# A change to a kernel

A Trainium2 kernel in raw Bass. Each change is traced through the code before it is run; then its result is given, and at the end why.

## The inputs

From the reference program:

~~~python
D_MODEL = 1024
BATCH = 1
SEQ = 256
DEPTH = 2
HEAD_DIM = 64
FOX_HEADS = 8
SB_HEADS = 8
DIFF_HEADS = 4
DIFF_VDIM = 2 * HEAD_DIM
FOX_WIDTH = FOX_HEADS * HEAD_DIM
SB_WIDTH = SB_HEADS * HEAD_DIM
DIFF_QK_WIDTH = DIFF_HEADS * 2 * HEAD_DIM
DIFF_V_WIDTH = DIFF_HEADS * DIFF_VDIM
BRANCH_WIDTH = 512
N_BRANCHES = 3
Q_BLOCK = 128
FFN_DIM = 3584
N_EXPERTS = 8
TOP_K = 2
RMS_EPS = 1e-6
ALIBI_MAX_BIAS = 8.0
N_DENSE = (DEPTH + 1) // 2
N_MOE = DEPTH // 2
SPLIT_SIZES = (FOX_WIDTH, FOX_WIDTH, FOX_WIDTH, FOX_HEADS,
               SB_WIDTH, SB_WIDTH, SB_WIDTH,
               DIFF_QK_WIDTH, DIFF_QK_WIDTH, DIFF_V_WIDTH,
               N_BRANCHES * D_MODEL)
IN_DIM = sum(SPLIT_SIZES)
kernel_name = 'hybrid_fox_stickbreak_diffattn_moe_block'
_drawn_inputs = setup_inputs
def setup_inputs(seed: int = 0) -> dict:
    key = jax.random.key(seed)
    ks = jax.random.split(key, 20)
    f32 = jnp.float32
    def nrm(k, shape, s):
        return jax.random.normal(k, shape, f32) * s
    return {
        'x': nrm(ks[0], (BATCH, SEQ, D_MODEL), 1.0),
        'c': nrm(ks[1], (BATCH, D_MODEL), 1.0),
        'w_ada': nrm(ks[2], (DEPTH, 2, D_MODEL, 3 * D_MODEL), D_MODEL ** -0.5),
        'b_ada': nrm(ks[3], (DEPTH, 2, 3 * D_MODEL), 0.01),
        'norm_g': 1.0 + nrm(ks[4], (DEPTH, 4, D_MODEL), 0.02),
        'w_in': nrm(ks[5], (DEPTH, D_MODEL, IN_DIM), D_MODEL ** -0.5),
        'fox_f_bias': 2.0 + nrm(ks[6], (DEPTH, FOX_HEADS), 0.5),
        'diff_lambda': nrm(ks[7], (DEPTH, 4, HEAD_DIM), 0.1),
        'diff_subln_g': 1.0 + nrm(ks[8], (DEPTH, DIFF_VDIM), 0.02),
        'w_branch': nrm(ks[9], (DEPTH, N_BRANCHES, BRANCH_WIDTH, D_MODEL), BRANCH_WIDTH ** -0.5),
        'w_out': nrm(ks[10], (DEPTH, D_MODEL, D_MODEL), D_MODEL ** -0.5),
        'ffn_w_gate': nrm(ks[11], (N_DENSE, D_MODEL, FFN_DIM), D_MODEL ** -0.5),
        'ffn_w_up': nrm(ks[12], (N_DENSE, D_MODEL, FFN_DIM), D_MODEL ** -0.5),
        'ffn_w_down': nrm(ks[13], (N_DENSE, FFN_DIM, D_MODEL), FFN_DIM ** -0.5),
        'moe_router': nrm(ks[14], (N_MOE, D_MODEL, N_EXPERTS), D_MODEL ** -0.5),
        'moe_w_gate': nrm(ks[15], (N_MOE, N_EXPERTS, D_MODEL, FFN_DIM), D_MODEL ** -0.5),
        'moe_w_up': nrm(ks[16], (N_MOE, N_EXPERTS, D_MODEL, FFN_DIM), D_MODEL ** -0.5),
        'moe_w_down': nrm(ks[17], (N_MOE, N_EXPERTS, FFN_DIM, D_MODEL), FFN_DIM ** -0.5),
    }
def setup_inputs(seed=0):
    import zlib
    import numpy as np
    out = dict(_drawn_inputs(seed))
    spreads = {}
    factors = {}
    for name, (base, spread) in spreads.items():
        noise = np.random.default_rng([zlib.crc32(name.encode()), seed]).standard_normal(out[name].shape)
        drawn = base * np.exp(spread * noise) if base else spread * noise
        out[name] = __import__('jax').numpy.asarray(drawn.astype(out[name].dtype))
    for name, factor in factors.items():
        out[name] = (out[name] * factor).astype(out[name].dtype)
    return out
~~~

## The kernel

This version passes the check below. Parts that the changes do not touch are left out, as marked.

~~~python
import math
from contextlib import ExitStack
import concourse.bass as bass
from concourse import mybir
F32 = mybir.dt.float32
F32R = mybir.dt.float32r
I32 = mybir.dt.int32
ACT = mybir.ActivationFunctionType
ALU = mybir.AluOpType
AX = mybir.AxisListType
P = 128
D = 1024
SEQ = 256
TILES = SEQ // P
# ... lines 15 to 17 left out
FFN = 3584
NB = 512
UC = 2
FB = FFN // NB
HALF = D // NB
# ... lines 23 to 43 left out
FT = 4
# ... lines 45 to 76 left out
def mixer_events(layer):
# ... lines 78 to 86 left out
    for pair, at in enumerate(PAIR_AT):
        ev.append((at, "pair", 2 * pair))
    for k, at in enumerate(SCORE_AT):
# ... lines 90 to 96 left out
    for n in range(3):
        for c in range(HALF):
            ev.append((JOB_END[layer][9 + 4 * n + 2 * c], "gates", n, c))
# ... lines 100 to 103 left out
    order = {"evac": 0, "gates": 0, "merge": 0, "values": 2, "probsT": 3, "oT": 4, "pair": 6, "scores": 6}
# ... lines 105 to 115 left out
MIX_PIECES = 4 * KC
FFN_PIECES = 2 * KC
# ... lines 118 to 121 left out
def build(nc, x, c, w_ada, b_ada, norm_g, w_in, fox_f_bias, diff_lambda, diff_subln_g, w_branch,
# ... lines 123 to 125 left out
    with ctx:
# ... lines 127 to 132 left out
        def sem(name):
            return ctx.enter_context(nc.semaphore(name))
# ... lines 135 to 167 left out
        zero_r = sb("zero_r", [P, NB], F32R)
# ... lines 169 to 220 left out
        aT_hi = sb("aT_hi", [P, 4, SEQ], F32R, into=ffn_stack)
        aT_lo = sb("aT_lo", [P, 4, SEQ], F32R, into=ffn_stack)
# ... lines 223 to 249 left out
        x_kept = h[:, 0].rearrange("p (a n) -> p a n", a=HALF)
# ... lines 251 to 256 left out
        ps = ctx.enter_context(nc.psum_tensor("ps", [P, 8, NB], F32))
# ... lines 258 to 262 left out
        hi_ready, lo_ready, unit_used = sem("hi_ready"), sem("lo_ready"), sem("unit_used")
# ... lines 264 to 281 left out
        gates_blank = sem("gates_blank")
        scores_done, max_ready, exp_done, comb_done = (
            sem("scores_done"), sem("max_ready"), sem("exp_done"), sem("comb_done"))
        soft_ready, loga_ready = sem("soft_ready"), sem("loga_ready")
        t_filled, t_half, t_read = sem("t_filled"), sem("t_half"), sem("t_read")
        values_done, o_half, o_ready = sem("values_done"), sem("o_half"), sem("o_ready")
        probs_scaled = sem("probs_scaled")
        mT_filled, mT_half, mT_ready = sem("mT_filled"), sem("mT_half"), sem("mT_ready")
        lam_a, lam_b = sem("lam_a"), sem("lam_b")
# ... lines 291 to 296 stand in the diff
        sum_hi, sum_lo, rows_final = sem("sum_hi"), sem("sum_lo"), sem("rows_final")
        weighted = sem("weighted")
        block_done, block_squared = sem("block_done"), sem("block_squared")
        rows_zeroed, rows_spread, xrow_landed = sem("rows_zeroed"), sem("rows_spread"), sem("xrow_landed")
        row_ready, xT_filled = sem("row_ready"), sem("xT_filled")
        back_landed = [sem(f"back_landed{t}") for t in range(TILES)]
        wr_ready = sem("wr_ready")
        router_done, wdiff_ready, wexp_ready, sel_ready = (
            sem("router_done"), sem("wdiff_ready"), sem("wexp_ready"), sem("sel_ready"))
# ... lines 306 to 319 left out
        PIECE0 = [0, MIX_PIECES, MIX_PIECES + FFN_PIECES]
        BIAS0 = [2, 6, 8]
# ... lines 322 to 324 left out
        def place(u):
            const, step = u
            return step * STEP_UNITS + const
        def raw_slot(u):
            return u[0] % RAW, raw[:, u[0] % RAW]
        def landings(u):
            const, step = u
            return step * (16 * STEP_UNITS // RAW) + 16 * (const // RAW + 1)
# ... lines 333 to 336 left out
        def w_slot(u):
            const, step = u
            for first in FIRST:
                if not isinstance(step, int):
                    break
                if place(u) in first:
                    return spare_hi[:, place(u) - first[0]], spare_lo[:, place(u) - first[0]]
            return w_hi[:, const % SPLIT], w_lo[:, const % SPLIT]
        def slot_free(u):
            const, step = u
            at = place(u)
            if isinstance(step, int):
# ... lines 349 to 365 left out
        def moe_steps(f, pas):
            return pas * FT + (FB + f)
# ... lines 368 to 385 left out
        def half_rows(tile, n0=0):
            return tile.rearrange("p (a n) -> p a n", a=HALF)
# ... lines 388 to 402 left out
        def turned_pair(s, t, b):
            bank = ([[6, 7, 0, 2], [1, 3, 6, 7]] if s == 1 else [[4, 5, 6, 7], [2, 3, 4, 5]])[t][b]
            return ps[:, bank, 0:SEQ].rearrange("p (c k) -> p c k", k=P)
# ... lines 406 to 420 left out
        def gathered_x(bank, k):
            return ps[:, bank + k // 4, (k % 4) * P:(k % 4 + 1) * P]
# ... lines 423 to 430 left out
        def by_chunk(tile):
            return tile.rearrange("p (a c) k -> p a (c k)", a=HALF)
        def by_tile(hT, c0=0, nc_=KC):
            return hT[:, c0:c0 + nc_, :].rearrange("p c (t k) -> p t c k", t=TILES)
# ... lines 435 to 444 left out
        def _(sp):
            def load_unit(u, src):
                s, slot = raw_slot(u)
                if not (isinstance(u[1], int) and place(u) < RAW):
                    sp.wait_ge(lo_ready, place(u) - RAW + 1)
                sp.dma_start(slot, src).then_inc(raw_landed[s], 16)
            def load_piece(p, s, part, c0):
                if not (isinstance(p[1], int) and p[0] + p[1] < ADA):
                    sp.wait_ge(ada_used, p[1] + (p[0] - ADA + 1))
                w = ada_rows(s)
                row = w[c0] if isinstance(c0, int) else w[bass.ds(c0, 1)].rearrange("o p n -> p (o n)")
# ... lines 456 to 471 left out
            def mixer(layer):
                p = 0
                for i in range(MIX_UNITS):
# ... lines 475 to 489 left out
                    while p < MIX_PIECES and PIECE_AT[p] + PIECE_LEAD <= i:
                        s, part = ADA_MIX[layer][p // KC]
                        if p % KC == 0:
                            load_bias(BIAS0[2 * layer] + p // KC, s, part)
                        load_piece((PIECE0[2 * layer] + p, 0), s, part, p % KC)
# ... lines 495 to 504 left out
            def ffn(u0, w_gate, w_up, w_down):
                def wide(at, step, w, cols):
                    for k in range(4):
                        load_unit((u0 + at + k, step), chunks(w)[:, UC * k:UC * (k + 1), cols])
                def down(at, step, f):
                    rows = w_down.rearrange("(f r) n -> f r n", r=NB)
                    rows = rows[f] if isinstance(f, int) else rows[bass.ds(f, 1)].rearrange("o r n -> (o r) n")
                    for k in range(4):
                        load_unit((u0 + at + k, step), chunks(rows)[
                            :, UC * (k % 2):UC * (k % 2 + 1), NB * (k // 2):NB * (k // 2 + 1)])
# ... lines 515 to 522 left out
                with sp.Fori(1, FB - 1) as f:
# ... lines 524 to 526 left out
                    down(16, f - 1, f - 1)
                    wide(8, f, w_gate, bass.ds(f * NB + NB, NB))
                for part in range(2):
                    load_piece((PIECE0[1] + 2 + part, (FB - 2) * 2), 2, part, FB - 1)
                wide(12, FB - 2, w_up, slice((FB - 1) * NB, FB * NB))
                down(16, FB - 2, FB - 2)
                for part in range(2):
                    load_piece((PIECE0[1] + 14 + part, 0), 2, part, KC - 1)
                down(PASS_UNITS - 4, 0, FB - 1)
            def expert(w, e):
                return w[0, e] if isinstance(e, int) else w[0][bass.ds(e, 1)].rearrange("o k n -> (o k) n")
            def block_of(rows, b):
                rows = rows.rearrange("(b p) n -> b p n", p=P)
                return rows[b] if isinstance(b, int) else rows[bass.ds(b, 1)].rearrange("o p n -> (o p) n")
# ... lines 541 to 549 left out
            def moe(pas, e, begun=0):
                first = isinstance(pas, int) and pas == 0
# ... lines 552 to 596 left out
            with sp.Fori(1, NE) as e:
# ... lines 598 to 677 left out
        def _(pe):
            mm = nc.tensor.matmul
            def unit(u, banks, stationary, c0, opens, closes, between=None):
                whi, wlo = w_slot(u)
                pe.wait_ge(lo_ready, place(u) + 1)
                for t, bank in enumerate(banks):
                    if t and between is not None:
                        between()
                    for k in range(UC):
                        hi, lo = stationary(t, c0 + k)
                        mm(bank, hi, whi[:, k], start=opens and k == 0, stop=False)
                        mm(bank, hi, wlo[:, k], start=False, stop=False)
                        last = mm(bank, lo, whi[:, k], start=False, stop=closes and k == UC - 1)
                return last.then_inc(unit_used, 1)
            def turned_unit(u, banks, c0, opens, closes, between):
                whi, wlo = w_slot(u)
                pe.wait_ge(lo_ready, place(u) + 1)
                for b, bank in enumerate(banks):
                    if b:
                        between()
                    for k in range(UC):
                        for half in range(2):
                            cols = slice((2 * b + half) * P, (2 * b + half + 1) * P)
                            o = bank[:, half * SEQ:(half + 1) * SEQ]
# ... lines 702 to 706 left out
                last.then_inc(unit_used, 1)
            def tile_unit(u, t, bank, stationary, c0, opens, closes, sums=None):
                whi, wlo = w_slot(u)
                if t == 0:
                    pe.wait_ge(lo_ready, place(u) + 1)
                for k in range(UC):
                    hi, lo = stationary(t, c0 + k)
                    mm(bank, hi, whi[:, k], start=opens and k == 0, stop=False)
                    if sums is not None:
                        column_sum(2, sums, ada_rows_summed, 1 - sums, (4 * k,))
                    mm(bank, hi, wlo[:, k], start=False, stop=False)
                    if sums is not None:
                        column_sum(2, sums, ada_rows_summed, 1 - sums, (4 * k + 1,))
                    last = mm(bank, lo, whi[:, k], start=False, stop=closes and k == UC - 1)
                    if sums is not None:
                        summed_to = column_sum(2, sums, ada_rows_summed, 1 - sums, (4 * k + 2, 4 * k + 3))
                        if k == UC - 1:
                            summed_to.then_inc(mod_summed, 1)
                if t == TILES - 1:
                    last.then_inc(unit_used, 1)
                return last
            def last_units(s, units):
                for t in range(TILES):
                    for n, (u, banks, stationary, c0, closes) in enumerate(units):
# ... lines 731 to 736 stand in the diff
            def first_units(s, units):
                turn_tile(s, 0)
                on_zeros(5 if s == 1 else 2, 4)
                for t in range(TILES):
                    for n, (u, banks, stationary, c0) in enumerate(units):
                        if t == 0 and n == 2:
                            turn_tile(s, 1)
                        pe.wait_ge(hT_ready, pairs_left(s, t) + n + 1)
                        tile_unit(u, t, banks[t], stationary, c0, n == 0, n == 3)
# ... lines 746 to 753 left out
            def bcast_sum(r, bank):
                for c in range(HALF):
                    last = mm(ps[:, bank + c], ones[:], ada_sum[:, r, c * NB:(c + 1) * NB], start=True, stop=True)
# ... lines 757 to 782 left out
            def summing_unit(u, banks, c0, closes):
                n = KC - 1
                whi, wlo = w_slot(u)
                pe.wait_ge(lo_ready, place(u) + 1)
# ... lines 787 to 789 left out
                for b, bank in enumerate(banks):
                    for k in range(UC):
                        for half in range(2):
                            cols = slice((2 * b + half) * P, (2 * b + half + 1) * P)
                            o = bank[:, half * SEQ:(half + 1) * SEQ]
# ... lines 795 to 808 left out
                last.then_inc(unit_used, 1)
            def first_unit(u, banks, c0):
                opens, pairs = c0 == 0, c0 // UC + 1
                whi, wlo = w_slot(u)
                def add(stationary, w, opens=False):
                    for t, bank in enumerate(banks):
                        for k in range(UC):
                            last = mm(bank, stationary[:, c0 + k, t * P:(t + 1) * P], w[:, k],
# ... lines 817 to 819 left out
                pe.wait_ge(hi_ready, place(u) + 1)
                add(hT_hi, whi, opens)
                pe.wait_ge(lo_ready, place(u) + 1)
                add(hT_hi, wlo)
                pe.wait_ge(hT_ready, pairs)
                add(hT_lo, whi).then_inc(unit_used, 1)
# ... lines 826 to 831 left out
            def on_zeros(bank, n):
                for _ in range(n):
                    mm(ps[:, bank], zero_r[:, 0:P], zero_r[:], start=True, stop=True)
# ... lines 835 to 852 left out
            def mixer(layer):
# ... lines 854 to 1008 left out
                if layer:
                    banks = [ps[:, pair(0)], ps[:, pair(0) + 1]]
                    first_units(2, [((MIX_AT[1] + i, 0), banks, of(hT_hi, hT_lo), c0)
                                    for i, (_, c0, _, _) in enumerate(units[:4])])
                for i, (j, c0, opens, closes) in enumerate(units):
# ... lines 1014 to 1043 left out
                    sta = of(oT_hi[:, n % 2], oT_lo[:, n % 2]) if kind == "br" else of(hT_hi, hT_lo)
# ... lines 1045 to 1057 left out
                    else:
                        unit((MIX_AT[layer] + i, 0), banks, sta, c0, opens, closes, half_way)
                    while ev and ev[0][0] == i:
                        event(ev.pop(0))
            def ffn(u0):
                tiles = range(TILES)
                gates = [ps[:, 4 + t] for t in tiles]
                ups = [ps[:, 6 + t] for t in tiles]
                downs = [[ps[:, 2 * c + t] for t in tiles] for c in range(HALF)]
                sta = of(hT_hi, hT_lo)
                act_sta = of(aT_hi, aT_lo)
# ... lines 1069 to 1077 stand in the diff
                    for t in tiles:
                        for k in range(4):
# ... lines 1080 to 1101 stand in the diff
                pe.wait_ge(xrow_landed, pas * 16 + 16)
                for k in range(KC):
                    last = nc.tensor.transpose(ps[:, 2 + k // 4, (k % 4) * P:(k % 4 + 1) * P],
                                               xrow[:, k * P:(k + 1) * P], ident[:])
                last.then_inc(xT_filled, 1)
            def moe(pas, last_one=False):
                def group(kind, f, units=range(4)):
                    banks = {"g": [4] if f == FT - 1 else [4, 5], "u": [5] if f == FT - 1 else [6, 7], "d": [0, 1]}[kind]
                    for k in units:
# ... lines 1111 to 1115 left out
                        for b, bank in enumerate(banks):
                            for c in range(n):
# ... lines 1118 to 1126 left out
                                mm(ps[:, bank], hi, whi[:, at], start=opens, stop=False)
                                mm(ps[:, bank], hi, wlo[:, at], start=False, stop=False)
                                last = mm(ps[:, bank], lo, whi[:, at], start=False, stop=closes)
                            if closes and kind == "d" and b == 0:
                                last.then_inc(first_closed, 1)
                        last.then_inc(unit_used, 1)
                def turn(f):
                    pe.wait_ge(act_done, moe_steps(f, pas) + 1)
                    n, bank = (4, 5) if f == FT - 1 else (8, 6)
                    for k in range(n):
                        last = nc.tensor.transpose(ps[:, bank + k // 4, (k % 4) * P:(k % 4 + 1) * P],
                                                   e_act[:, k * P:(k + 1) * P], ident[:])
                    last.then_inc(aT_filled, 1)
                if isinstance(pas, int):
# ... lines 1141 to 1148 left out
                for f in (1, 2):
                    pe.wait_ge(silu_done, moe_steps(f, pas))
                    group("g", f, (0, 1))
                    turn(f - 1)
                    group("g", f, (2, 3))
                    pe.wait_ge(aT_ready, moe_steps(f, pas))
                    group("u", f)
                    if f == 1:
                        if isinstance(pas, int):
# ... lines 1158 to 1161 left out
                    if f == 2 and isinstance(pas, int):
                        turn_own()
                pe.wait_ge(silu_done, moe_steps(3, pas))
                group("g", 3, (0, 1))
                turn(2)
                group("g", 3, (2, 3))
                group("u", 3)
                if isinstance(pas, int):
# ... lines 1170 to 1172 left out
                pe.wait_ge(aT_ready, moe_steps(3, pas))
                group("d", 2, (0, 1))
                turn(3)
                group("d", 2, (2, 3))
                pe.wait_ge(aT_ready, moe_steps(4, pas))
# ... lines 1178 to 1185 left out
            def add_last():
                for t in range(TILES):
                    pe.wait_ge(sum_lo, t + 1)
                    for b in range(HALF):
# ... lines 1190 to 1192 left out
                    for b in range(HALF):
# ... lines 1194 to 1255 left out
            with pe.Fori(1, final) as pas:
# ... lines 1257 to 1260 left out
        def _(act):
            own = Own(act, act_own)
            go = nc.scalar.activation
            def split(u):
                const, step = u
                act.wait_ge(raw_landed[raw_slot(u)[0]], landings(u))
                if not isinstance(step, int) or slot_free(u):
                    act.wait_ge(unit_used, slot_free(u))
                go(w_slot(u)[0], raw_slot(u)[1], ACT.Copy).then_inc(hi_ready, 1)
# ... lines 1270 to 1278 left out
            def square_block(s, t, i):
                if t:
                    act.wait_ge(unit_used, y_units(s, i))
# ... lines 1282 to 1302 left out
            def fill_pair(s, t, b):
# ... lines 1304 to 1313 left out
                go(by_tile(hT_hi, UC * b, UC)[:, t], xg_full[:, UC * b:UC * b + UC], ACT.Copy).then_inc(hT_half, 1)
            def raw_high(t, half):
                act.wait_ge(hT_filled, raw_left(t, half) + 1)
                go(by_tile(hT_hi, 4 * half, 4)[:, t], raw_x(t, half), ACT.Copy).then_inc(hT_half, 1)
# ... lines 1318 to 1342 left out
            def last_result(final):
                act.wait_ge(first_closed, final + 1)
                go(w_hi_more[:, 0, WIDE:WIDE + NB], ps[:, 0], ACT.Copy, scale=own_weight[:, 0:1]).then_inc(last_hi, 1)
                act.wait_ge(unit_used, final * MOE_UNITS + (MOE_UNITS + FFN_AT[1]))
                go(w_hi_more[:, 0, WIDE + NB:2 * WIDE], ps[:, 1], ACT.Copy, scale=own_weight[:, 0:1]
                   ).then_inc(last_hi, 1)
            def last_close():
                for t in range(TILES):
                    for b in range(HALF):
# ... lines 1352 to 1363 left out
            def first_norm(half):
# ... lines 1365 to 1381 left out
                go(hT_hi[:, UC * b:UC * b + UC], full[:, 1], ACT.Copy).then_inc(hT_half, 1)
            def keep_x(half):
                act.wait_ge(hT_filled, 2 * half + 2)
                go(x_kept if half else mod_gate.rearrange("p (b n) -> p b n", n=NB), ps[:, 4 + 2 * half:6 + 2 * half],
                   ACT.Copy).then_inc(x_saved, 1)
            def first_block(i):
                act.wait_ge(moe_landed[i], moe_landings(i, 0))
                go(moe_w(i)[0], moe_raw(i), ACT.Copy).then_inc(hi_ready, 1)
            def mixer(layer):
                heads0, uses0 = NH * layer, NT * layer
                base = MIX_AT[layer]
                def job_wait(j):
                    act.wait_ge(unit_used, base + JOB_END[layer][j] + 1)
                def event(e):
                    what = e[1]
                    if what == "wff":
                        act.wait_ge(small_landed, 64 * (layer + 1))
                        go(wff_split[:, :, 0], wff[:], ACT.Copy).then_inc(wff_half, 1)
                    elif what == "ff":
                        act.wait_ge(t_filled, uses0 + T_AT[e[1:]] + 1)
                        act.wait_ge(gates_blank, layer + 1)
                        go(cumT[0:16, :], psT[0:16, 0:SEQ], ACT.Copy).then_inc(t_read, 1)
                    elif what == "consts":
                        act.wait_ge(mixconst_ready, layer + 1)
                        for hd in range(4):
                            go(head_dist(hd), distf[:], ACT.Copy, scale=2.0 ** (-2 * (hd + 1)))
                        go(mask_r[:], maskf[:], ACT.Copy).then_inc(mask_ready, 1)
# ... lines 1409 to 1416 left out
                    elif what == "cumT":
                        act.wait_ge(t_filled, uses0 + T_AT[e[1:]] + 1)
                        go(cumT[:], psT[:, 0:SEQ], ACT.Copy).then_inc(t_read, 1)
                    elif what == "evac":
# ... lines 1421 to 1424 left out
                        if kind == "v":
                            if n == DIFF:
                                act.wait_ge(values_done, heads0 + 8)
                            go(values_in[:, n % 2], src, ACT.Copy).then_inc(job_read, 1)
                        else:
                            go(qkT[:, n % 2, "qk".index(kind)].rearrange("p (a c) k -> p a (c k)", a=2), src, ACT.Copy,
# ... lines 1431 to 1459 left out
                    elif what == "probsT":
                        k = e[2]
                        act.wait_ge(t_filled, uses0 + T_AT[e[1:]] + 1)
                        go(probsT[:, k % 2], psT[:, 0:3 * P], ACT.Copy).then_inc(t_read, 1)
                    elif what == "values" and HEADS[e[2]][0] != DIFF and e[2] % 2:
                        n, hd = HEADS[e[2]]
                        act.wait_ge(values_done, heads0 + e[2] + 1)
                        go(oT_hi[:, n, hd // 2], turned_values(e[2]), ACT.Copy).then_inc(o_half, 1)
                    elif what == "oT":
                        act.wait_ge(t_filled, uses0 + T_AT[e[1:]] + 1)
                        go(by_tile(oT_hi[:, 0], 0, 4)[:, e[2]], psT.rearrange("p (c k) -> p c k", k=P), ACT.Copy
# ... lines 1471 to 1475 left out
                    elif what == "gates":
# ... lines 1477 to 1482 left out
                    elif what == "mergedT":
                        half = e[2]
                        act.wait_ge(mT_filled, 2 * layer + half + 1)
                        dst = by_tile(hT_hi, 4 * half, 4)
                        for t in range(TILES):
                            last = go(dst[:, t], ps[:, 4 + 2 * half + t].rearrange("p (c k) -> p c k", k=P), ACT.Copy)
                        last.then_inc(mT_half, 1)
                limit = base + MIX_UNITS
                for e in EVENTS[layer]:
                    split_to(min(base + int(e[0]) + 1 + AHEAD, limit))
                    event(e)
                split_to(limit)
            def ffn(u0):
# ... lines 1496 to 1502 stand in the diff
                    act.wait_ge(aT_filled, f + 1)
                    for t in range(TILES):
                        last = go(by_tile(aT_hi, 0, 4)[:, t], ups[:, t].rearrange("p (c k) -> p c k", k=P), ACT.Copy)
                    last.then_inc(aT_half, 1)
# ... lines 1507 to 1522 stand in the diff
                def splits(lo, hi):
                    for i in range(lo, hi):
                        act.wait_ge(moe_landed[i % MOE_RAW], moe_landings(i, pas))
                        if not (first and i < SPLIT):
                            act.wait_ge(unit_used, moe_place(i, pas) - SPLIT + 1)
                        if i < AHEAD:
                            go(moe_w(i)[0][:, 0:WIDE], moe_raw(i)[:, 0:WIDE], ACT.Copy).then_inc(hi_begun, 1)
                            go(moe_w(i)[0][:, WIDE:UNIT], moe_raw(i)[:, WIDE:UNIT], ACT.Copy).then_inc(hi_ready, 1)
                        else:
                            go(moe_w(i)[0], moe_raw(i), ACT.Copy).then_inc(hi_ready, 1)
                def silu(f):
                    act.wait_ge(unit_used, moe_place(MOE_AT["g", f] + 4, pas))
                    act.wait_ge(act_done, moe_steps(f, pas))
                    n = 1 if f == FT - 1 else 2
                    go(half_rows(e_gate)[:, 0:n], ps[:, 4:4 + n], ACT.Silu).then_inc(silu_done, 1)
                def turned(f):
                    act.wait_ge(aT_filled, moe_steps(f, pas) + 1)
                    if f == FT - 1:
                        go(eT_hi_end.rearrange("p c k -> p (c k)"), ps[:, 5], ACT.Copy).then_inc(aT_half, 1)
                    else:
                        go(by_chunk(eT_hi), ps[:, 6:8], ACT.Copy).then_inc(aT_half, 1)
# ... lines 1544 to 1547 left out
                def weigh(t):
                    act.wait_ge(back_landed[t], 32)
                    go(y_rows[:, 0, t], y_rows[:, 0, t], ACT.Copy, scale=rs[:, 7, t:t + 1]).then_inc(weighted, 1)
                def sum_split(t):
                    act.wait_ge(summed, t + 1)
                    go(hi_wide[:, t, WIDE:2 * WIDE], y_rows[:, 0, t], ACT.Copy).then_inc(sum_hi, 1)
# ... lines 1554 to 1560 left out
                silu(0)
                splits(8, 13)
                turned(0)
                splits(13, 16)
                silu(1)
                splits(16, 25)
                turned(1)
# ... lines 1568 to 1571 left out
                silu(2)
                splits(28, 37)
                turned(2)
                splits(37, 40)
                silu(3)
                if last_one:
# ... lines 1578 to 1580 left out
                    turned(3)
# ... lines 1582 to 1592 left out
                turned(3)
# ... lines 1594 to 1596 left out
                go(xg_hi[:], xg_full, ACT.Copy).then_inc(xg_half, 1)
                splits(46, 48)
            def result(n):
                act.wait_ge(unit_used, n * MOE_UNITS + FFN_AT[1])
                act.wait_ge(out_free, n)
                go(half_rows(e_out), ps[:, 0:2], ACT.Copy).then_inc(out_copied, 1)
# ... lines 1603 to 1605 left out
            go(ident_r[:], ident[:], ACT.Copy)
            use_exp_ln()
            for t in range(TILES):
                square_rows(0, t)
                act.wait_ge(rstd_ready, t + 1)
                go(diag[:, t], ident[:], ACT.Copy, scale=stat[:, 14 + t:15 + t]).then_inc(diag_ready, 1)
# ... lines 1612 to 1628 left out
            for t in range(TILES):
                go(h[:, t], xs[:, t], ACT.Copy, scale=stat[:, 14 + t:15 + t]).then_inc(xhat_ready, 1)
# ... lines 1631 to 1634 left out
            for half in range(2):
# ... lines 1636 to 1642 left out
                go(by_chunk(xg_hi)[:, half], by_chunk(xg_full)[:, half], ACT.Copy).then_inc(xg_half, 1)
# ... lines 1644 to 1648 left out
            with act.Fori(1, final) as pas:
# ... lines 1650 to 1655 left out
        def _(dve):
# ... lines 1657 to 1660 left out
            def split(u):
                dve.wait_ge(hi_ready, place(u) + 1)
                whi, wlo = w_slot(u)
                tt(wlo, raw_slot(u)[1], whi.bitcast(F32), ALU.subtract).then_inc(lo_ready, 1)
# ... lines 1665 to 1669 left out
            def piece(p, s, part, c0, bias=None):
                dve.wait_ge(ada_landed[p[0] % ADA], p[1] * (16 // ADA) + 16 * (p[0] // ADA + 1))
                if not (isinstance(p[1], int) and p[0] == 0):
                    dve.wait_ge(ada_used, p[1] + p[0])
                total = ada_sum[:, region(s, part)]
                if bias is not None:
                    dve.wait_ge(bias_landed, 16 * (bias + 1))
                w = ada_piece[:, p[0] % ADA]
                col = c_silu[:, c0:c0 + 1] if isinstance(c0, int) else c_cur[:, 0:1]
                ins = stt(total, w, col, total if bias is None else ada_bias[:], ALU.mult, ALU.add)
                ins.then_inc(ada_used, 1)
                if bias is not None:
                    dve.wait_ge(ada_used, p[0] + 1)
                    dve.sem_inc(bias_used, 1)
            def gate(s):
                bank = gate_bank(s)
                dve.wait_ge(sums_bcast, 1 + s)
                dve.wait_ge(gpost_landed, 16 * (s + 1))
                tt(half_rows(mod_gate), ps[:, bank:bank + 2], half_rows(g_post), ALU.mult).then_inc(gate_ready, 1)
# ... lines 1689 to 1715 left out
            def low_pair(s, t, b):
                dve.wait_ge(hT_half, pairs_left(s, t) + b + 1)
                tt(by_tile(hT_lo, UC * b, UC)[:, t], xg_full[:, UC * b:UC * b + UC],
                   by_tile(hT_hi, UC * b, UC)[:, t].bitcast(F32), ALU.subtract).then_inc(hT_ready, 1)
# ... lines 1720 to 1729 left out
            def raw_low(t, half):
                dve.wait_ge(hT_half, raw_left(t, half) + 1)
                tt(by_tile(hT_lo, 4 * half, 4)[:, t], raw_x(t, half), by_tile(hT_hi, 4 * half, 4)[:, t].bitcast(F32),
                   ALU.subtract).then_inc(hT_ready, 1)
# ... lines 1734 to 1769 left out
            def last_close():
# ... lines 1771 to 1774 left out
                for t in range(TILES):
                    for b in range(HALF):
# ... lines 1777 to 1790 left out
            def first_scale(half):
                for pair_ in range(2):
                    b = 2 * half + pair_
                    blocks = slice(UC * b, UC * b + UC)
                    bank = ps[:, first_bank(half, pair_)]
                    dve.wait_ge(mod_summed if half else first_summed, pair_ + 1)
                    own(stt(mod_col[:, 0, blocks], bank[:, blocks], 1.0, g_col[:, blocks, 0], ALU.add, ALU.mult))
                    copy(mod_col[:, 1, blocks], bank[:, KC + UC * b:KC + UC * b + UC]
                         ).then_inc(scale_ready if half else first_scaled, 1)
            def first_norm(half):
# ... lines 1801 to 1805 left out
                for b in (2 * half, 2 * half + 1):
# ... lines 1807 to 1809 left out
                    tt(hT_lo[:, UC * b:UC * b + UC], full[:, b % 2], hT_hi[:, UC * b:UC * b + UC].bitcast(F32),
                       ALU.subtract).then_inc(hT_ready, 1)
            def modulated(out, rows, k):
                return ts(out, rows, mod_col[:, 0, k:k + 1], mod_col[:, 1, k:k + 1], ALU.mult, ALU.add)
            def mixer(layer):
                heads0, uses0 = NH * layer, NT * layer
                base = MIX_AT[layer]
                def event(e):
                    what = e[1]
                    if what == "wff":
                        dve.wait_ge(wff_half, layer + 1)
                        tt(wff_split[:, :, 1], wff[:], wff_split[:, :, 0].bitcast(F32), ALU.subtract
# ... lines 1822 to 1828 left out
                    elif what == "lam":
# ... lines 1830 to 1834 left out
                        stt(fgate[:, 3], fgate[:, 0], 0.0, fgate[:, 2], ALU.min, ALU.subtract).then_inc(logf_ready, 1)
                    elif what == "cum":
# ... lines 1837 to 1839 left out
                        own(tt(cum_split[:, :, 8:16], src, cum_split[:, :, 0:8].bitcast(F32), ALU.subtract))
# ... lines 1841 to 1844 left out
                    elif what == "lam2":
                        dve.wait_ge(lam_b, layer + 1)
                        own(tt(lam[:, 4:5], lam[:, 3:4], lam[:, 2:3], ALU.subtract))
                        own(ts(lam[:, 5:6], lam[:, 4:5], -lam_init[layer], None, ALU.add))
                        own(ts(subln[:], subln[:], 1.0 - lam_init[layer], None, ALU.mult))
                    elif what == "scores":
                        k = e[2]
                        branch = HEADS[k][0]
                        if branch == SB:
# ... lines 1854 to 1861 left out
                            tt(soft[:, k % 2], z, tail[:], ALU.subtract).then_inc(loga_ready, 1)
# ... lines 1863 to 1908 left out
                    elif what == "values" and e[2] % 2:
                        n, hd = HEADS[e[2]]
                        dve.wait_ge(o_half, 8 * layer + (e[2] + 1) // 2)
                        tt(oT_lo[:, n, hd // 2], turned_values(e[2]), oT_hi[:, n, hd // 2].bitcast(F32), ALU.subtract
# ... lines 1913 to 1923 left out
                    elif what == "oT":
                        dve.wait_ge(t_half, 2 * layer + e[2] + 1)
                        tt(by_tile(oT_lo[:, 0], 0, 4)[:, e[2]], psT.rearrange("p (c k) -> p c k", k=P),
                           by_tile(oT_hi[:, 0], 0, 4)[:, e[2]].bitcast(F32), ALU.subtract).then_inc(t_read, 1)
                    elif what == "merge":
# ... lines 1929 to 1931 left out
                        dve.wait_ge(unit_used, base + JOB_END[layer][j] + 1)
# ... lines 1933 to 1945 left out
                    elif what == "mergedT":
                        half = e[2]
                        dve.wait_ge(mT_half, 2 * layer + half + 1)
                        for t in range(TILES):
                            last = tt(by_tile(hT_lo, 4 * half, 4)[:, t],
                                      ps[:, 4 + 2 * half + t].rearrange("p (c k) -> p c k", k=P),
                                      by_tile(hT_hi, 4 * half, 4)[:, t].bitcast(F32), ALU.subtract)
# ... lines 1953 to 1955 left out
                for i in range(MIX_UNITS):
# ... lines 1957 to 1960 left out
                    while p < MIX_PIECES and PIECE_AT[p] <= i:
                        s, part = ADA_MIX[layer][p // KC]
                        piece((PIECE0[2 * layer] + p, 0), s, part, p % KC,
                              BIAS0[2 * layer] + p // KC if p % KC == 0 else None)
                        p += 1
            def ffn(u0):
                ups = ps[:, 6:8]
                def splits(at, step, k):
                    for i in range(k):
                        split((u0 + at + i, step))
                def product(f, at, step):
                    dve.wait_ge(silu_done, f + 1)
                    dve.wait_ge(unit_used, place((u0 + at, step)))
                    tt(act_s[:], gate_s[:], ups, ALU.mult).then_inc(act_done, 1)
                def turned(f):
                    dve.wait_ge(aT_half, f + 1)
                    for t in range(TILES):
# ... lines 1978 to 1990 stand in the diff
                    copy(c_cur[:], c_silu[:, bass.ds(f, 1)]).then_inc(ccur_ready, 1)
                    dve.wait_ge(ccur_ready, f)
                    for part in range(2):
# ... lines 1994 to 2001 stand in the diff
                    piece((PIECE0[1] + 14 + part, 0), 2, part, KC - 1)
            def moe_split(i, pas):
                whi, wlo = moe_w(i)
                if not isinstance(pas, int) and i < AHEAD:
                    for half, begun in enumerate((hi_begun, hi_ready)):
                        cols = slice(half * WIDE, (half + 1) * WIDE)
                        dve.wait_ge(begun, moe_place(i, pas) + 1 if half else AHEAD * pas + i + 1)
                        last = tt(wlo[:, cols], moe_raw(i)[:, cols], whi[:, cols].bitcast(F32), ALU.subtract)
                    last.then_inc(lo_ready, 1)
                    return
                dve.wait_ge(hi_ready, moe_place(i, pas) + 1)
                tt(wlo, moe_raw(i), whi.bitcast(F32), ALU.subtract).then_inc(lo_ready, 1)
            def moe(pas, last_one=False):
                def splits(lo, hi):
                    for i in range(lo, hi):
                        moe_split(i, pas)
# ... lines 2018 to 2021 left out
                def sum_rest(t):
                    dve.wait_ge(sum_hi, t + 1)
                    tt(lo_wide[:, t, WIDE:2 * WIDE], y_rows[:, 0, t], hi_wide[:, t, WIDE:2 * WIDE].bitcast(F32),
                       ALU.subtract).then_inc(sum_lo, 1)
                def product(f):
                    dve.wait_ge(silu_done, moe_steps(f, pas) + 1)
                    dve.wait_ge(unit_used, moe_place(MOE_AT["u", f] + 4, pas))
                    n, bank = (1, 5) if f == FT - 1 else (2, 6)
                    tt(half_rows(e_act)[:, 0:n], half_rows(e_gate)[:, 0:n], ps[:, bank:bank + n], ALU.mult
                       ).then_inc(act_done, 1)
                def turned(f):
                    dve.wait_ge(aT_half, moe_steps(f, pas) + 1)
                    if f == FT - 1:
                        ins = tt(eT_lo_end.rearrange("p c k -> p (c k)"), ps[:, 5],
                                 eT_hi_end.rearrange("p c k -> p (c k)").bitcast(F32), ALU.subtract)
                    else:
                        ins = tt(by_chunk(eT_lo), ps[:, 6:8], by_chunk(eT_hi).bitcast(F32), ALU.subtract)
                    ins.then_inc(aT_ready, 1)
                if isinstance(pas, int):
# ... lines 2041 to 2043 left out
                    product(0)
                    rows_of_slots()
                else:
                    splits(0, 11)
                    product(0)
                splits(11, 13)
                turned(0)
                splits(13, 19)
                product(1)
                splits(19, 25)
                turned(1)
                if isinstance(pas, int):
                    pick_own()
                splits(25, 31)
                product(2)
                splits(31, 37)
                if isinstance(pas, int):
                    keep_own()
                turned(2)
                splits(37, 43)
                product(3)
                if last_one:
                    splits(43, 45)
                    add_weighted(0)
                    turned(3)
# ... lines 2069 to 2076 left out
                turned(3)
                splits(45, 47)
                dve.wait_ge(xg_half, pas + 3)
                tt(xg_lo[:], xg_full, xg_hi[:].bitcast(F32), ALU.subtract).then_inc(xg_ready, 1)
# ... lines 2081 to 2086 left out
            def pick_own():
                own(ts(expert_f[:, 8:9], expert_f[:, MAX_OVER:MAX_OVER + 1], float(P), -float(P), ALU.mult, ALU.add))
                own(ts(row_own[:], row_f[:], expert_f[:, 8:9], None, ALU.subtract))
# ... lines 2090 to 2099 left out
            def routing():
# ... lines 2101 to 2116 left out
                tt(rs[:, 4], rs[:, 2], rs[:, 0], ALU.subtract).then_inc(wdiff_ready, 1)
# ... lines 2118 to 2125 left out
            def first_split(half):
# ... lines 2127 to 2130 left out
                return tt(wlo[:, cols], moe_raw(0)[:, cols], whi[:, cols].bitcast(F32), ALU.subtract)
            def gathered_low(half):
                dve.wait_ge(xg_half, half + 1)
                tt(by_chunk(xg_lo)[:, half], by_chunk(xg_full)[:, half], by_chunk(xg_hi)[:, half].bitcast(F32),
                   ALU.subtract).then_inc(xg_ready, 1)
# ... lines 2136 to 2143 left out
            def second_passes():
                own(nc.vector.tensor_tensor_scan(rt[:, 11, 0], rt[:, 10, 0], zero_r[:, 0:NE].bitcast(F32), 0.0,
# ... lines 2146 to 2154 left out
            def rows_of_slots():
# ... lines 2156 to 2160 left out
                own(stt(jump, rt[:, 11, 0], float(P), base, ALU.mult, ALU.subtract))
# ... lines 2162 to 2168 left out
            def last_result():
                for b in range(HALF):
                    cols = slice(WIDE + b * NB, WIDE + (b + 1) * NB)
                    dve.wait_ge(last_hi, b + 1)
                    stt(w_lo_more[:, 0, cols], ps[:, b], own_weight[:, 0:1], w_hi_more[:, 0, cols].bitcast(F32),
                        ALU.mult, ALU.subtract).then_inc(last_lo, 1)
            own(nc.vector.memset(g_post[:], 0.0))
            own(nc.vector.memset(g_pre[:], 0.0))
            own(nc.vector.memset(zero_r[:].bitcast(F32), 0.0))
# ... lines 2178 to 2247 left out
~~~

## The check

Each version is built for the chip and then run in the instruction-level simulator with its race detector on. The run must end, and the outputs must be finite and agree with the reference within bounds. A version can fail by a data race, a semaphore race, a deadlock, NaN or inf, wrong values, a read of memory that it has not written, or a refusal by the build. The simulator fills memory that was never written with NaN and refuses most reads of bytes that still belong to an earlier tile.

## Change 1, to the kernel above

~~~diff
--- before.py
+++ after.py
@@ -291,6 +291,7 @@
         dsum_ready, drstd_ready, dscaled = sem("dsum_ready"), sem("drstd_ready"), sem("dscaled")
         silu_done, act_done, ccur_ready = sem("silu_done"), sem("act_done"), sem("ccur_ready")
         aT_filled, aT_half, aT_ready = sem("aT_filled"), sem("aT_half"), sem("aT_ready")
+        end_half, end_ready = sem("end_half"), sem("end_ready")
         out_copied, out_stored, out_free = sem("out_copied"), sem("out_stored"), sem("out_free")
         own_picked, own_turned, own_kept = sem("own_picked"), sem("own_turned"), sem("own_kept")
         first_closed, last_hi, last_lo = sem("first_closed"), sem("last_hi"), sem("last_lo")
@@ -731,6 +732,8 @@
                         sums = n if s == 1 and t == 1 and n < 2 else None
                         if sums is not None:
                             pe.wait_ge(ada_used, MOD_PIECES[2][sums])
+                        if s == 1 and t == 0 and n < 2:
+                            pe.wait_ge((end_ready, aT_ready)[n], (1, FB)[n])
                         last = tile_unit(u, t, banks[t], stationary, c0, False, closes, sums)
                         if closes and t == 0:
                             last.then_inc(y_done, 1)
@@ -1069,9 +1072,11 @@
                 def wide(at, step, banks, units=range(4)):
                     for k in units:
                         unit((u0 + at + k, step), banks, sta, UC * k, k == 0, k == 3)
-                def down(at, step):
+                def down(at, step, last_turn=None):
                     for c in range(HALF):
                         for k in range(2):
+                            if last_turn is not None and (c, k) == (HALF - 1, 1):
+                                turn(last_turn)
                             unit((u0 + at + 2 * c + k, step), downs[c], act_sta, UC * k, False, False)
                 def turn(f):
                     pe.wait_ge(act_done, f + 1)
@@ -1080,22 +1085,23 @@
                             last = nc.tensor.transpose(ups[t][:, k * P:(k + 1) * P], act_s[:, t, k * P:(k + 1) * P],
                                                        ident[:])
                     last.then_inc(aT_filled, 1)
-                first_units(1, [((u0 + k, 0), gates, sta, UC * k) for k in range(4)])
-                wide(4, 0, ups)
-                for c in range(HALF):
-                    for bank in downs[c]:
-                        mm(bank, zero_r[:, 0:P], zero_r[:], start=True, stop=False)
-                with pe.Fori(1, FB) as f:
+                def step(f, last_turn=None):
                     pe.wait_ge(silu_done, f)
                     wide(8, f - 1, gates, (0, 1))
                     turn(f - 1)
                     wide(8, f - 1, gates, (2, 3))
                     pe.wait_ge(aT_ready, f)
                     wide(12, f - 1, ups)
-                    down(16, f - 1)
-                turn(FB - 1)
+                    down(16, f - 1, last_turn)
+                first_units(1, [((u0 + k, 0), gates, sta, UC * k) for k in range(4)])
+                wide(4, 0, ups)
+                for c in range(HALF):
+                    for bank in downs[c]:
+                        mm(bank, zero_r[:, 0:P], zero_r[:], start=True, stop=False)
+                with pe.Fori(1, FB - 1) as f:
+                    step(f)
+                step(FB - 1, FB - 1)
                 gate(1)
-                pe.wait_ge(aT_ready, FB)
                 last_units(1, [((u0 + PASS_UNITS - 4 + 2 * c + k, 0), downs[c], act_sta, UC * k, k == 1)
                                for c in range(HALF) for k in range(2)])
             def turn_xrow(pas):
@@ -1496,7 +1502,7 @@
                 gates, ups = ps[:, 4:6], ps[:, 6:8]
                 def silu(f, at, step):
                     act.wait_ge(unit_used, place((u0 + at, step)))
-                    if not isinstance(f, int):
+                    if not isinstance(f, int) or f > 0:
                         act.wait_ge(act_done, f)
                     go(gate_s[:], gates, ACT.Silu).then_inc(silu_done, 1)
                 def turned(f):
@@ -1507,16 +1513,31 @@
                 def splits(at, step, k):
                     for i in range(k):
                         split((u0 + at + i, step))
-                splits(4, 0, 3)
-                silu(0, 4, 0)
-                splits(7, 0, 4)
-                with act.Fori(1, FB) as f:
+                def last_turned(k):
+                    act.wait_ge(aT_filled, FB)
+                    if k:
+                        act.wait_ge(unit_used, place((u0 + 20, FB - 2)))
+                        act.wait_ge(end_ready, 1)
+                    for t in range(TILES):
+                        last = go(by_tile(aT_hi, UC * k, UC)[:, t],
+                                  ups[:, t, UC * k * P:UC * (k + 1) * P].rearrange("p (c k) -> p c k", k=P), ACT.Copy)
+                    last.then_inc(aT_half if k else end_half, 1)
+                def step_begun(f):
                     splits(11, f - 1, 2)
                     turned(f - 1)
                     splits(13, f - 1, 2)
                     silu(f, 12, f - 1)
+                splits(4, 0, 3)
+                silu(0, 4, 0)
+                splits(7, 0, 4)
+                with act.Fori(1, FB - 1) as f:
+                    step_begun(f)
                     splits(15, f - 1, 8)
-                turned(FB - 1)
+                step_begun(FB - 1)
+                splits(15, FB - 2, 7)
+                last_turned(0)
+                splits(22, FB - 2, 1)
+                last_turned(1)
                 splits(PASS_UNITS - 1, 0, 1)
             def moe(pas, last_one=False):
                 first = isinstance(pas, int)
@@ -1978,13 +1999,14 @@
                         last = tt(by_tile(aT_lo, 0, 4)[:, t], ups[:, t].rearrange("p (c k) -> p c k", k=P),
                                   by_tile(aT_hi, 0, 4)[:, t].bitcast(F32), ALU.subtract)
                     last.then_inc(aT_ready, 1)
-                splits(4, 0, 3)
-                piece((PIECE0[1], 0), 2, 0, 0, BIAS0[1])
-                splits(7, 0, 2)
-                piece((PIECE0[1] + 1, 0), 2, 1, 0, BIAS0[1] + 1)
-                splits(9, 0, 2)
-                product(0, 8, 0)
-                with dve.Fori(1, FB) as f:
+                def last_turned(k):
+                    dve.wait_ge(aT_half if k else end_half, FB if k else 1)
+                    for t in range(TILES):
+                        last = tt(by_tile(aT_lo, UC * k, UC)[:, t],
+                                  ups[:, t, UC * k * P:UC * (k + 1) * P].rearrange("p (c k) -> p c k", k=P),
+                                  by_tile(aT_hi, UC * k, UC)[:, t].bitcast(F32), ALU.subtract)
+                    last.then_inc(aT_ready if k else end_ready, 1)
+                def step_begun(f):
                     splits(11, f - 1, 2)
                     turned(f - 1)
                     splits(13, f - 1, 2)
@@ -1994,8 +2016,20 @@
                         piece((PIECE0[1] + 2 + part, (f - 1) * 2), 2, part, f)
                     splits(15, f - 1, 4)
                     product(f, 16, f - 1)
+                splits(4, 0, 3)
+                piece((PIECE0[1], 0), 2, 0, 0, BIAS0[1])
+                splits(7, 0, 2)
+                piece((PIECE0[1] + 1, 0), 2, 1, 0, BIAS0[1] + 1)
+                splits(9, 0, 2)
+                product(0, 8, 0)
+                with dve.Fori(1, FB - 1) as f:
+                    step_begun(f)
                     splits(19, f - 1, 4)
-                turned(FB - 1)
+                step_begun(FB - 1)
+                splits(19, FB - 2, 3)
+                last_turned(0)
+                splits(22, FB - 2, 1)
+                last_turned(1)
                 splits(PASS_UNITS - 1, 0, 1)
                 gate(1)
                 for part in range(2):
~~~

### Trace

1. Hunks in order.
 - Semaphores: `end_half`, `end_ready` added.
 - PE `last_units`: for s == 1, t == 0, n < 2, waits on `end_ready` >= 1, then `aT_ready` >= FB.
 - PE `down`: optional `last_turn`, which calls `turn(last_turn)` before the unit (c, k) = (1, 1).
 - PE `ffn`: loop body becomes `step(f)`; `Fori(1, FB - 1)`, then `step(FB-1, FB-1)`; the old `turn(FB - 1)` and `wait_ge(aT_ready, FB)` are removed.
 - ACT `silu`: the `act_done` wait is kept for integer f > 0.
 - ACT: `last_turned(k)` writes `aT_hi` chunks 2k..2k+1 from `ups` (banks 6, 7); the last trip is peeled; `splits(15, FB-2, 8)` becomes 7, half 0, 1, half 1.
 - DVE: the same peel, with `aT_lo`.

2. Constants. FFN = 3584 and NB = 512 give FB = 7; HALF = 2; UC = 2. One trip uses 12 units (wide 8, wide 12, down 16 are four each), but `place` multiplies step by `STEP_UNITS`, whose line is left out. `load_piece` uses `(f-1)*2` for its step in the ada ring, not a unit step. The unit list at step f-1 is 8..19, so unit 20 at step f-1 is unit 8 at step f if STEP_UNITS = 12. Splits 11..22 per trip are twelve, which agrees. Last trip: step FB-2 = 5, units (8..19, 5); then 20..23 at step 5 are the last downs, also `PASS_UNITS - 4 .. PASS_UNITS - 1` at step 0, so PASS_UNITS = 8 + 6*12 + 4 = 84, and unit (23, 5) = place 83.

3. PE trips. Old: f = 1..6. New loop: f = 1..5, then `step(6, 6)`. `wait_ge(silu_done, 6)`, `wide(8, 5)`, `turn(5)`, `aT_ready` >= 6, `wide(12, 5)`, `down(16, 5, 6)`. Inside `down`, order is (16), (17), (18), `turn(6)`, (19). `turn(6)` waits `act_done` >= 7, then transposes `act_s` into `ups`, banks 6 and 7. The unit after it uses `downs[1]`, banks 2 and 3, with stationary `aT` chunks 2, 3 of block 5. Same six trips plus one final turn.

4. Can `turn(6)` overwrite `ups` while DVE still multiplies? `product(6, 16, 5)` reads `ups` and increments `act_done` to 7 on completion. `turn(6)` waits for 7. Ordered. Does DVE's product wait on something PE issues only after `turn(6)`? It needs `silu_done` >= 7 and `unit_used` >= place(16, 5), met by wide(12..15, 5), earlier on PE. ACT's `silu(6, 12, 5)` needs `unit_used` >= place(12, 5), met by wide(8..11), and `act_done` >= 6, from product(5). No cycle here.

5. Does `last_turned(0)` on ACT overwrite `aT_hi` chunks 0, 1 while PE still reads block 5? Readers: units 16 and 18 (k = 0, c0 = 0) read chunks 0, 1; units 17 and 19 read chunks 2, 3. ACT waits `aT_filled` >= FB = 7, incremented by the last transpose of `turn(6)`. Per the Trainium skill's TensorE page, MATMULs start and complete in program order, and a transpose is a MATMUL in transpose mode; only LDWEIGHTS are pulled ahead. So at the increment, units 16, 17, 18 have finished reading. Unit 19's LDWEIGHTS may be pulled ahead but reads chunks 2, 3. `stationary(t, c0 + k)` for unit 19: c0 = UC*1 = 2, chunks 2, 3. Half 0 is disjoint in SBUF. A race detector might want an explicit semaphore, but the increment is engine-attached on the same in-order queue.

6. Half 1: ACT waits `unit_used` >= place((u0+20, 5)). `unit_used` counts finished units, so reaching place(20, 5) means unit 19 finished, as `slot_free`-style waits elsewhere use it (`place((u0 + at, step))` in `silu`). Chunks 2, 3 are then free. `by_tile(aT_hi, UC*k, UC)[:, t]` gives [P, 2, 128]; the source `ups[:, t, 256k:256k+256]` as [P, 2, 128]. Shapes agree; both are PSUM reads with SBUF F32R writes, as in `turned`.

7. PSUM bank conflicts. ACT and DVE both read banks 6, 7 in halves. ACT half 0 reads; it increments `end_half`; DVE half 0 waits `end_half` >= 1, reads the same banks, and increments `end_ready`. ACT half 1 waits `end_ready` >= 1 before reading. Then `aT_half` reaches 7, DVE waits `aT_half` >= FB = 7. Is `aT_half` 6 before? `turned(0..5)` gives six. Good: the two engines never share a bank at one moment. PE after `turn(6)`: unit 19 writes banks 2, 3. `gate(1)` on PE writes whichever bank `gate_bank(1)` names; that helper's line is left out.

8. Is `gate(1)` on PE newly earlier than the readers of banks 6, 7? Before, PE ran `turn(6)`, `gate(1)`, then the wait on `aT_ready` >= 7. So `gate(1)` already ran while ACT and DVE read banks 6 and 7; its banks were therefore disjoint from those or guarded. Now one unit sits between, and the banks it needs (4, 5 are the other free pair) hold gates: read by silu(6), which finished before product(6), hence before `turn(6)`. Order retained. The DVE `gate(1)` still comes after all its turned work.

9. Deadlock between splits and the ring. PE unit 19 at step 5 waits `lo_ready` place(19, 5)+1; DVE's `splits(19, FB-2, 3)` covers units 19, 20, 21 before `last_turned(0)`. ACT's `splits(15, FB-2, 7)` covers 15..21 before `last_turned(0)`. So unit 19 is split by ACT and DVE ahead of half 0. Do those splits wait on units beyond `turn(6)`? `slot_free` waits on `unit_used` for place − SPLIT roughly; SPLIT's value is left out. Can it be bounded? In the passing trip ACT splits 15..22 at step f-1 before `turned(f)` (after splits 11, 12 of the next trip, i.e. 23, 24), whose `aT_filled` comes from PE `turn(f)` after units 8, 9 of step f, that is 20, 21.

10. Test: ACT must split 21 before half 0, and `turn(6)` sits after unit 18. If splitting 21 needs unit 19 used (SPLIT = 2), PE finishes unit 19 without needing ACT half 0; PE never waits on `end_ready` before unit 19. Unit 19 needs only splits up to 19. So whatever the ring, PE reaches the end of unit 19 and ACT reaches split 21 if it needs units <= 19. Split 22 needs unit 22 − SPLIT used; it stands between half 0 and half 1. If that unit were 20, PE would need `end_ready` >= 1, given by half 0 already: `last_units` n = 0 waits `end_ready` alone. But tile order runs t outer, so `unit_used` for 20 comes only in t = 1, after all four units at t = 0, unit 23 included.

11. Unit 23's split: ACT `splits(PASS_UNITS - 1, 0, 1)` after half 1. The passing code split 22 before `turned(6)`, and all of 20..23 had to be split before any of them is released by t = 1, so SPLIT must be at least 4; splits 20..23 need only units <= 19. The same bound holds now. DVE `lo_ready` 22 precedes `last_turned(1)`, 23 follows it. No cycle.

12. `last_units` waits. n enumerates units (c, k) = (0,0), (0,1), (1,0), (1,1). n = 0 reads chunks 0, 1: `end_ready` >= 1. n = 1 reads 2, 3: `aT_ready` >= 7. `last_units(1, ...)` is the only s == 1 use needing these; another layer's call carries s other than 1. Is `aT_ready` 7 reachable? turned(0..5) six, half 1 one. `aT_lo` half 0 overwritten by DVE after `end_half`, which follows `aT_filled` 7: units 16, 18 done. `aT_lo` half 1 after `aT_half` 7, after unit 19.

13. Peeled integers. `slot_free` and `w_slot` branch on `isinstance(step, int)`; peeled step 5 is an int, place(u) large. In `w_slot`, `place(u) in first` picks spare slots for the first units of some phases in `FIRST`; lines left out. SP still loads (12, FB-2), (16, FB-2) with ints in the passing code, and unit places 72+ were previously split with step f-1 registers except the last four. `FIRST` ranges would have to contain this middle place to matter. `slot_free` int branch is left out; it must return the count for `unit_used` and was used by ints for (PASS_UNITS-1, 0). For step_begun units 11, 12 at f = 6: fine.

14. DVE `step_begun(6)`: does it contain `copy(c_cur[:], c_silu[:, bass.ds(f, 1)])` with f = 6, an int; `bass.ds(6, 1)` is start and size, a fixed slice. `ccur_ready` >= 6, and the copy increments it to 6. `piece((PIECE0[1]+2+part, 10), 2, part, f)`: with f int, `col = c_silu[:, 6:7]`, not `c_cur`; `c_silu` was written long before. The result equals. `p[1]` = 10 is an int and `p[0]` is nonzero: the wait `ada_used` >= 10 + p[0] stands. SP `load_piece((PIECE0[1]+2+part, (FB-2)*2), ..., FB-1)` matches column 6 and step 10. The ring landing `p[1]*(16//ADA)` is the same expression: 10*16/ADA is integral if ADA is 2, as with the register.

15. `silu(6, 12, 5)`: `f > 0` now keeps `act_done` >= 6, so `gate_s` is not overwritten before product(5). ACT's condition for f = 0 remains skipped. `turned(5)` on ACT waits `aT_filled` >= 6; on PE the `down(16, 4)` of the previous trip precedes `turn(5)`, so `aT_hi` is free.

16. Weighing. Riskiest access: `aT_hi` half 0 rewritten while unit 19 runs; closed by `aT_filled` on the last transpose and disjoint chunks. PSUM reads alternate through `end_half` and `end_ready`. Unprinted remainder: `slot_free`'s int branch and `gate(1)`'s banks. The forecast is a pass.

Verdict before the run: it passes the check (chance of passing: 83 in 100).

### Result

The version passed the check.

## Why change 1 passed

A near version failed with a data race:

~~~text
PsumBankConflict: PSUM bank conflict (core 0): Activation READ(ps) and the earlier DVE READ(ps) both use PSUM bank 6, partitions 0-31, and nothing orders them: the earlier instruction is DVE instruction #499 and engine Activation is only synchronized with DVE instructions through #496.
Prior Instruction I-11562 : DVE TensorTensor wait:S[end_half]>=1 out=[dt.float32r@aT_lo_set:[[1024, 128], [256, 2], [1, 128]]] in=[dt.float32@ps_set+3072:[[4096, 128], [1, 256]], dt.float32@aT_hi_set:[[1024, 128], [256, 2], [1, 128]]] op=AluOpType.subtract 
[cut]
~~~

From that version to this one:

~~~diff
--- before.py
+++ after.py
@@ -292,5 +292,5 @@
         silu_done, act_done, ccur_ready = sem("silu_done"), sem("act_done"), sem("ccur_ready")
         aT_filled, aT_half, aT_ready = sem("aT_filled"), sem("aT_half"), sem("aT_ready")
-        end_filled, end_half, end_ready = sem("end_filled"), sem("end_half"), sem("end_ready")
+        end_half, end_ready = sem("end_half"), sem("end_ready")
         out_copied, out_stored, out_free = sem("out_copied"), sem("out_stored"), sem("out_free")
         own_picked, own_turned, own_kept = sem("own_picked"), sem("own_turned"), sem("own_kept")
@@ -1077,7 +1077,7 @@
                         for k in range(2):
                             if last_turn is not None and (c, k) == (HALF - 1, 1):
-                                turn(last_turn, end_filled)
+                                turn(last_turn)
                             unit((u0 + at + 2 * c + k, step), downs[c], act_sta, UC * k, False, False)
-                def turn(f, filled):
+                def turn(f):
                     pe.wait_ge(act_done, f + 1)
                     for t in tiles:
@@ -1085,9 +1085,9 @@
                             last = nc.tensor.transpose(ups[t][:, k * P:(k + 1) * P], act_s[:, t, k * P:(k + 1) * P],
                                                        ident[:])
-                    last.then_inc(filled, 1)
+                    last.then_inc(aT_filled, 1)
                 def step(f, last_turn=None):
                     pe.wait_ge(silu_done, f)
                     wide(8, f - 1, gates, (0, 1))
-                    turn(f - 1, aT_filled)
+                    turn(f - 1)
                     wide(8, f - 1, gates, (2, 3))
                     pe.wait_ge(aT_ready, f)
@@ -1515,7 +1515,8 @@
                         split((u0 + at + i, step))
                 def last_turned(k):
-                    act.wait_ge(end_filled, 1)
+                    act.wait_ge(aT_filled, FB)
                     if k:
                         act.wait_ge(unit_used, place((u0 + 20, FB - 2)))
+                        act.wait_ge(end_ready, 1)
                     for t in range(TILES):
                         last = go(by_tile(aT_hi, UC * k, UC)[:, t],
~~~

The weakest place is PSUM banks 6 and 7, which ACT and DVE now read in halves. Both halves of a tile lie in one bank: `ups[:, t, UC * k * P:UC * (k + 1) * P]`. DVE's half 0 starts after `end_half`, while ACT moves on through `splits(22, FB - 2, 1)` to half 1.

In the near version ACT's half 1 waited only for `end_filled` and `unit_used`. Neither tells ACT that DVE has finished half 0. The message names the pair: the DVE subtract that waits `S[end_half]>=1` and reads at offset 3072, which is 6 × 512, bank 6, against an ACT read of the same bank. ACT was synchronized only through DVE #496, and the subtract is #499.

This version adds `act.wait_ge(end_ready, 1)`. DVE raises `end_ready` on its last half-0 subtract, and DVE's half 1 waits for `aT_half` at `FB`, so the two engines take turns.

The deciding rule stands in the message and in the Trainium skill's PSUM page: two different engines on one bank and quadrant at once collide, two reads included. Changing `end_filled` to `aT_filled` does not supply this order. Neither version was run on a chip.

The trace in hindsight. The forecast was right. Step 7 decided it: it followed `end_half`, `end_ready` and `aT_half` through banks 6 and 7. Step 16 ranked the `aT_hi` rewrite as the riskiest access, while the near run failed at the pair of step 7.

Step 13 is false in "were previously split with step f-1 registers except the last four": of those places, only unit `PASS_UNITS - 1` was split with an integer step on ACT and DVE, since `splits(15, f - 1, 8)` and its DVE counterpart reached unit 22 with the register. Four integer units is PE's count in `last_units`.

Steps 8, 10, 11, 13 and 14 leaned on left-out lines: `gate_bank`, `SPLIT`, `slot_free`, `FIRST`, `ADA`. The pass settles those doubts for the simulator.

To carry over. When one evacuation of a PSUM bank by two engines is cut into halves, check that the first engine's second read waits for the second engine's first read, since disjoint columns of one bank still collide.
